# A change to a kernel

A Trainium2 kernel in Tile. Each change is traced through the code before it is run; then its result is given, and at the end why.

## The inputs

From the reference program:

~~~python
D_MODEL = 1024
BATCH = 1
SEQ = 1024
DEPTH = 2
MEM_LEN = 256
EPS = 1e-6
GLA_HEADS = 4
GLA_DV = 96
GLA_DK = 48
GLA_QK = GLA_HEADS * GLA_DK
GLA_WIDTH = GLA_HEADS * GLA_DV
GLA_GATE_RANK = 16
GLA_TAU = 16.0
GLA_CHUNK = 64
CONV_WIDTH = 256
CONV_K = 3
MLA_HEADS = 6
MLA_NOPE = 64
MLA_ROPE = 32
MLA_V = 64
MLA_Q_RANK = 256
MLA_KV_RANK = 256
MLA_WIDTH = MLA_HEADS * MLA_V
ROPE_BASE = 10000.0
Q_BLOCK = 128
D_MIX = GLA_WIDTH + CONV_WIDTH + MLA_WIDTH
MEM_HEADS = 4
MEM_HEAD_DIM = 128
MEM_INNER = MEM_HEADS * MEM_HEAD_DIM
IN_SPLITS = (GLA_QK, GLA_QK, GLA_WIDTH, GLA_GATE_RANK, GLA_WIDTH,
             CONV_WIDTH, CONV_WIDTH, CONV_WIDTH, CONV_WIDTH,
             MLA_Q_RANK, MLA_KV_RANK, MLA_ROPE, MLA_WIDTH)
IN_WIDTH = sum(IN_SPLITS)
kernel_name = 'hybrid_gla_shortconv_mla_memory_trunk'
_drawn_inputs = setup_inputs
def setup_inputs(seed: int = 0) -> dict:
    key = jax.random.key(seed)
    ks = jax.random.split(key, 24)
    f32 = jnp.float32
    def dense(k, fan_in, fan_out):
        return jax.random.normal(k, (DEPTH, fan_in, fan_out), f32) * (fan_in ** -0.5)
    def gain(k, n):
        return 1.0 + 0.02 * jax.random.normal(k, (DEPTH, n), f32)
    x = jax.random.normal(ks[0], (BATCH, SEQ, D_MODEL), f32)
    mem = jax.random.normal(ks[1], (BATCH, MEM_LEN, D_MODEL), f32)
    offset = jax.random.randint(ks[2], (BATCH, 1), 0, 1024, dtype=jnp.int32)
    positions = jnp.arange(SEQ, dtype=jnp.int32)[None, :] + offset
    return {
        'x': x,
        'mem': mem,
        'positions': positions,
        'norm_mix': gain(ks[3], D_MODEL),
        'w_in': dense(ks[4], D_MODEL, IN_WIDTH),
        'gla_w_gate': dense(ks[5], GLA_GATE_RANK, GLA_QK),
        'gla_b_gate': 0.02 * jax.random.normal(ks[6], (DEPTH, GLA_QK), f32),
        'gla_norm': gain(ks[7], GLA_DV),
        'conv_w': jax.random.normal(ks[8], (DEPTH, CONV_K, CONV_WIDTH), f32) * (CONV_K ** -0.5),
        'mla_q_norm': gain(ks[9], MLA_Q_RANK),
        'mla_w_uq': dense(ks[10], MLA_Q_RANK, MLA_HEADS * (MLA_NOPE + MLA_ROPE)),
        'mla_kv_norm': gain(ks[11], MLA_KV_RANK),
        'mla_w_ukv': dense(ks[12], MLA_KV_RANK, MLA_HEADS * (MLA_NOPE + MLA_V)),
        'w_out': dense(ks[13], D_MIX, D_MODEL),
        'norm_xattn': gain(ks[14], D_MODEL),
        'norm_mem': gain(ks[15], D_MODEL),
        'mem_wq': dense(ks[16], D_MODEL, MEM_INNER),
        'mem_wk': dense(ks[17], D_MODEL, MEM_INNER),
        'mem_wv': dense(ks[18], D_MODEL, MEM_INNER),
        'mem_wo': dense(ks[19], MEM_INNER, D_MODEL),
        'norm_final': 1.0 + 0.02 * jax.random.normal(ks[20], (D_MODEL,), f32),
    }
def setup_inputs(seed=0):
    import zlib
    import numpy as np
    out = dict(_drawn_inputs(seed))
    spreads = {}
    factors = {'gla_b_gate': 8.0,
     'gla_norm': 5.538,
     'mla_q_norm': 8.0,
     'mla_kv_norm': 8.0,
     'norm_xattn': 8.0,
     'norm_mem': 8.0,
     'norm_final': 2.95}
    for name, (base, spread) in spreads.items():
        noise = np.random.default_rng([zlib.crc32(name.encode()), seed]).standard_normal(out[name].shape)
        drawn = base * np.exp(spread * noise) if base else spread * noise
        out[name] = __import__('jax').numpy.asarray(drawn.astype(out[name].dtype))
    for name, factor in factors.items():
        out[name] = (out[name] * factor).astype(out[name].dtype)
    return out
~~~

## The kernel

This version passes the check below. Parts that the changes do not touch are left out, as marked.

~~~python
import math
from contextlib import ExitStack
import numpy as np
import concourse.bass as bass
import concourse.tile as tile
from concourse import mybir
from concourse._compat import with_exitstack
F32 = mybir.dt.float32
F32R = mybir.dt.float32r
I32 = mybir.dt.int32
U32 = mybir.dt.uint32
AF = mybir.ActivationFunctionType
ALU = mybir.AluOpType
AX = mybir.AxisListType
P = 128
D = 1024
S = 1024
NT = S // P
KT = D // P
DEPTH = 2
MEM = 256
EPS = 1e-6
DK = 48
DV = 96
CH = 64
NCHUNK = S // CH
TAU = 16.0
HEADS = 6
MHEADS = 4
SCALE = 1.0 / math.sqrt(96)
XSCALE = 1.0 / math.sqrt(128)
NWIN = 25
NEG = -1e30
def weave(*gens):
    live = [[g, n, 0.0] for g, n in gens]
    while live:
        for item in list(live):
            item[2] += item[1]
            while item[2] >= 1.0:
                item[2] -= 1.0
                try:
                    next(item[0])
                except StopIteration:
                    live.remove(item)
                    break
def chain(*gens):
    for g in gens:
        yield from g
def run(g):
    for _ in g:
        pass
BUFS = {"s": 64, "p": 8, "pt": 6, "tq": 1}
BANKS = {"mm": 2, "S": 3, "t": 2, "v": 1}
class Trunk:
    def __init__(self, ctx, tc, A, depth=DEPTH, dbg=None):
        self.tc = tc
        self.nc = tc.nc
        self.A = A
        self.depth = depth
        self.dbg = dbg or {}
        self.cp = ctx.enter_context(tc.tile_pool(name="cp", bufs=1))
        self.sp = ctx.enter_context(tc.tile_pool(name="sp", bufs=1))
        self.wp = ctx.enter_context(tc.tile_pool(name="wp", bufs=1))
        self.mp = ctx.enter_context(tc.tile_pool(name="mp", bufs=1))
        self.dp = ctx.enter_context(tc.tile_pool(name="dp", bufs=1, space=bass.MemoryType.DRAM))
        self.pp = ctx.enter_context(tc.tile_pool(name="pp", bufs=1, space=bass.MemoryType.PSUM))
    def g(self, name, dtype=F32, tag="s", shape=None):
        return self.sp.tile(shape or [P, 512], dtype, tag=tag, bufs=BUFS[tag], name=name)
    def g2(self, name, dtype=F32, tag="s"):
        return [self.g(f"{name}_{c}", dtype, tag) for c in range(2)]
    def parts(self, name):
        return self.g2(name + "_h", F32R), self.g2(name + "_l", F32R)
    def psum(self, tag, name, shape=None):
        return self.pp.tile(shape or [P, 512], F32, tag=tag, bufs=BANKS[tag], name=name)
    def small(self, name, n=4):
        return self.mp.tile([P, n], F32, tag="small", bufs=16, name=name)
    def wload(self, ap, shape, name):
        nc = self.nc
        raw = self.wp.tile(shape, F32, tag="wr", bufs=2, name=name + "_r")
        hi = self.wp.tile(shape, F32R, tag="w", bufs=6, name=name + "_h")
        lo = self.wp.tile(shape, F32R, tag="w", bufs=6, name=name + "_l")
        nc.sync.dma_start(raw, ap)
        n = shape[1]
        nc.scalar.copy(hi, raw)
        step = max(1, n // 2)
        for a in range(0, n, step):
            b = slice(a, a + step)
            self.sub(nc.gpsimd, lo[:, b], raw[:, b], hi[:, b])
        return hi, lo
    def wtile(self, ap, name, k=KT):
        hi, lo = self.wload(ap.rearrange("p (k c) -> p k c", k=k), [P, k, ap.shape[1] // k], name)
        return lambda kk: (hi[:, kk, :], lo[:, kk, :])
    def sub(self, eng, lo, src, hi):
        eng.tensor_tensor(lo, src, hi.bitcast(F32), op=ALU.subtract)
    def mul(self, eng, out, a, b):
        eng.tensor_tensor(out, a, b, op=ALU.mult)
    def split(self, hi, lo, src, g=None, eng=None):
        nc = self.nc
        eng = eng or nc.vector
        if g is None:
            nc.scalar.copy(hi, src)
            self.sub(eng, lo, src, hi)
        else:
            nc.scalar.activation(hi, src, AF.Copy, scale=g)
            nc.vector.scalar_tensor_tensor(lo, src, g, hi.bitcast(F32), op0=ALU.mult, op1=ALU.subtract)
    def setup(self):
        nc, A, cp = self.nc, self.A, self.cp
        self.ident = cp.tile([P, P], F32, name="ident")
        nc.sync.dma_start(self.ident, A["c_ident"])
        self.ones = cp.tile([P, P], F32, name="ones")
        nc.vector.memset(self.ones, 1.0)
        self.eps = cp.tile([P, 1], F32, name="eps")
        nc.vector.memset(self.eps, EPS)
        self.gains = cp.tile([P, A["gains"].shape[1]], F32, name="gains")
        nc.sync.dma_start(self.gains, A["gains"])
    def setup2(self):
        nc, A, cp = self.nc, self.A, self.cp
        self.tri = cp.tile([P, P], F32, name="tri")
        nc.sync.dma_start(self.tri, A["c_tri"])
        self.gmask = cp.tile([P, P], F32, name="gmask")
        nc.sync.dma_start(self.gmask, A["c_gmask"])
        self.cmask = cp.tile([P, 256], F32, name="cmask")
        nc.sync.dma_start(self.cmask, A["c_cmask"])
        self.dup = cp.tile([64, P], F32, name="dup")
        nc.sync.dma_start(self.dup, A["c_dup"])
        self.atb = []
        for i in range(2):
            a = cp.tile([P, 2 * P], F32, name=f"atb{i}")
            nc.gpsimd.memset(a, 0.0)
            self.atb.append(a)
        self.atn = 0
    def gain(self, l, what, i=0):
        off = GOFF[(l, what)] + i
        return self.gains[:, off : off + 1]
    def rope_args(self):
        nc, A, cp = self.nc, self.A, self.cp
        self.te = cp.tile([P, S], F32, name="te")
        self.to = cp.tile([P, S], F32, name="to")
        posi = self.g("posi", I32, "p")
        for c in range(2):
            nc.sync.dma_start(
                posi[64 * c : 64 * c + 64], A["positions"][:, c * 512 : c * 512 + 512].broadcast_to([64, 512])
            )
# ... lines 144 to 151 left out
        for inv, pieces in RED:
            e.tensor_scalar(n, ang, inv, magic, op0=ALU.mult, op1=ALU.add)
            e.tensor_scalar(n, n, -magic, 1.0, op0=ALU.add, op1=ALU.mult)
            for c in pieces:
                e.scalar_tensor_tensor(ang, n, -c, ang, op0=ALU.mult, op1=ALU.add)
        nc.scalar.activation(n, ang, AF.Abs)
        e.tensor_scalar(ang, ang, cb, cc, op0=ALU.mult, op1=ALU.add)
        e.scalar_tensor_tensor(ang, n, ca, ang, op0=ALU.mult, op1=ALU.add)
        pi = float(np.float32(math.pi))
        if pi > math.pi:
# ... lines 162 to 166 left out
    def rope_tables(self):
        nc = self.nc
        for c in range(2):
            cs = slice(c * 512, c * 512 + 512)
            src = self.ang[64 * c : 64 * c + 64]
            nc.scalar.activation(self.te[64:128, cs], src, AF.Sin)
            nc.scalar.activation(self.to[0:64, cs], src, AF.Sin)
        ins = nc.scalar.preload_act_table_set("natural_log_exp_and_others")
        self.tc.keep_in_program_order(ins)
        return ins
    def rstd_half(self, acc, out, n, name, scale=None, tag="mm"):
        nc = self.nc
        ps = self.psum(tag, f"{name}_ms")
        nc.tensor.matmul(ps, self.ones, acc, start=True, stop=True)
        nc.scalar.activation(out, ps, AF.Ln, scale=1.0 / n, bias=self.eps)
        nc.scalar.activation(out, out, AF.Exp, scale=-0.5)
        if scale is not None:
            nc.vector.tensor_scalar(out, out, scale, None, op0=ALU.mult)
    def begin_stream(self, l, what):
        self.xn = []
        self.acc = None
        self.norm_of = (l, what)
    def absorb(self, m, ht, c, name, src=None):
        nc = self.nc
        l, what = self.norm_of
        if c == 0:
            self.xn.append(self.parts(f"{name}_x{m}"))
            if m == 0:
                self.acc = self.g2(f"{name}_acc", tag="p")
        xh, xl = self.xn[m]
        s = ht if src is None else src
        self.split(xh[c], xl[c], s, self.gain(l, what, m))
        if m == 0:
            nc.scalar.activation(self.acc[c], s, AF.Square)
# ... lines 201 to 204 left out
        nc.sync.dma_start(self.hd[m][c], ht)
    def mm3(self, ps, a, b, first, last, **k):
        nc = self.nc
        nc.tensor.matmul(ps, a[0], b[0], start=first, stop=False, **k)
        nc.tensor.matmul(ps, a[0], b[1], start=False, stop=False, **k)
        nc.tensor.matmul(ps, a[1], b[0], start=False, stop=last, **k)
    def proj(self, ps, w, xs, c):
        n = len(xs)
        for k in range(n):
            xh, xl = xs[k]
            self.mm3(ps, w(k), (xh[c], xl[c]), k == 0, k == n - 1)
    def prelude(self):
        nc, A = self.nc, self.A
        self.hd = [[self.dp.tile([P, 512], F32, name=f"hd{m}_{c}") for c in range(2)] for m in range(KT)]
# ... lines 219 to 236 left out
    def mem_prelude(self):
        nc, A = self.nc, self.A
        self.memd = [self.dp.tile([P, 2, MEM], F32, name=f"memd{g}") for g in range(4)]
# ... lines 240 to 267 left out
    def win(self, l, i, name, dst, tags=("mm",)):
        nc = self.nc
        w = self.wtile(self.A["w_in"][l, i], f"win{l}_{i}")
        for c in range(2):
            ps = self.psum(tags[c % len(tags)], f"{name}_ps{c}")
            self.proj(ps, w, self.x1, c)
            nc.vector.tensor_tensor(dst(c), ps, self.R[c], op=ALU.mult)
            yield
    def silu(self, g, name):
        nc = self.nc
        tmp = self.g(name, tag="pt")
        nc.gpsimd.tensor_scalar(tmp, g, -40.0, 3e38, op0=ALU.max, op1=ALU.min)
        nc.scalar.activation(tmp, tmp, AF.Exp, scale=-1.0)
        nc.scalar.activation(tmp, tmp, AF.Ln, bias=1.0)
        nc.scalar.activation(tmp, tmp, AF.Exp, scale=-1.0)
        self.mul(nc.gpsimd, g, g, tmp)
    def gate(self, l, i, dram, name):
        gs = []
        def dst(c):
            gs.append(self.g(f"{name}_{c}", tag="pt"))
            return gs[-1]
        n = 0
        for _ in self.win(l, i, name, dst):
            self.silu(gs[n], f"{name}s_{n}")
            self.nc.sync.dma_start(dram[n], gs[n])
            n += 1
            yield
    def in_qk(self, l, p, tags=(("mm",), ("mm",))):
        self.gq[p] = self.g2(f"gq{l}_{p}")
        yield from self.win(l, 5 * p, f"gq{l}_{p}", lambda c: self.gq[p][c], tags[0])
        self.gk[p] = self.g2(f"gk{l}_{p}")
        yield from self.win(l, 5 * p + 1, f"gk{l}_{p}", lambda c: self.gk[p][c], tags[1])
# ... lines 300 to 316 left out
    def gla_front(self, l, p):
        nc = self.nc
        bias = self.gain(l, "gbias", p)
        dec = self.mp.tile([P, NCHUNK], F32, tag="dec", bufs=2, name=f"dec{l}_{p}")
        self.dec[p] = dec
        q0 = self.gq[p]
# ... lines 323 to 349 left out
    def gla_start(self, l):
        nc = self.nc
        self.dec = [None, None]
        self.wg = self.g(f"wg{l}", shape=[16, 2, P])
        nc.sync.dma_start(self.wg, self.A["w_gate"][l])
        self.glr = self.g2(f"glr{l}")
        for c in range(2):
            nc.vector.tensor_copy(self.glr[c][0:16], self.gq[0][c][0:16])
        self.kr = self.g2(f"kr{l}")
        for c in range(2):
            for dst, (q, r) in enumerate(((0, 64), (1, 0), (1, 0), (0, 64))):
                nc.sync.dma_start(self.kr[c][dst * 16 : dst * 16 + 16], self.gq[q][c][r : r + 16])
    def gla_body(self, l, p):
        nc = self.nc
        q, k, dec = self.gq[p], self.gk[p], self.dec[p]
        Q = None
        st = None
        for t in range(NT):
# ... lines 368 to 400 left out
            for n in range(2):
# ... lines 402 to 406 left out
                Qn = self.mp.tile([P, DV], F32, tag="Q", bufs=3, name=f"Q{l}_{p}_{ci}")
                if Q is None:
                    nc.vector.tensor_copy(Qn, u)
                else:
                    nc.vector.scalar_tensor_tensor(Qn, Q, dec[:, ci - 1 : ci], u, op0=ALU.mult, op1=ALU.add)
                Q = Qn
                st = self.mp.tile([P, DV], F32, tag="st", bufs=5, name=f"st{l}_{p}_{ci}")
                nc.scalar.activation(st, Q, AF.Copy, scale=dec[:, ci : ci + 1])
            o = self.psum("v", f"o{l}_{p}_{t}")
            for h in range(2):
                oc = slice(h * DV, (h + 1) * DV)
                nc.tensor.matmul(
                    o[:, oc], ab[:, h * P : (h + 1) * P], gv[:, (2 * p + h) * DV : (2 * p + h + 1) * DV],
                    start=True, stop=False, skip_group_check=True,
                )
                for n in range(2):
                    if states[n] is None:
                        continue
                    nc.tensor.matmul(
                        o[64 * n : 64 * n + 64, oc],
                        q[h][c][:, (t % 4) * P + 64 * n : (t % 4) * P + 64 * n + 64], states[n],
                        start=False, stop=True, skip_group_check=True,
                    )
            nc.scalar.copy(osb[:, t % 2, :], o[:, 0:192])
            if t % 2 == 1:
                sq = self.g(f"osq{l}_{p}_{t}", tag="p", shape=[P, 2, 192])
                self.mul(nc.gpsimd, sq, osb, osb)
                ms = self.small(f"oms{l}_{p}_{t}", 4)
                nc.vector.tensor_reduce(ms, sq.rearrange("p t (h d) -> p (t h) d", d=DV), axis=AX.X, op=ALU.add)
                nc.scalar.activation(ms, ms, AF.Ln, scale=1.0 / DV, bias=self.eps)
                nc.scalar.activation(ms, ms, AF.Exp, scale=-0.5)
                for j in range(2):
# ... lines 439 to 444 left out
                    )
                    nc.sync.dma_start(self.god[tt][:, 192 * p : 192 * p + 192], ov)
                yield
    def gla_mix(self, l):
        nc = self.nc
        for j in range(2):
            hi, lo = self.parts(f"mix{l}_{3 + j}")
            for c in range(2):
                self.split(hi[c], lo[c], self.cy[j][c], eng=nc.gpsimd)
            self.mix[3 + j] = (hi, lo)
        for c in range(2):
            go = []
            for j in range(4):
                go.append(self.g(f"go{l}_{c}_{j}", shape=[P, 384]))
                nc.sync.dma_start(go[j], self.god[4 * c + j])
            for f in range(3):
                if c == 0:
                    self.mix[f] = self.parts(f"mix{l}_{f}")
                hi, lo = self.mix[f]
                gt = self.g(f"ggl{l}_{f}_{c}", tag="p")
                nc.sync.dma_start(gt, self.ggd[f][c])
                ps = self.psum("t", f"gmps{l}_{f}_{c}")
                for j in range(4):
                    nc.tensor.transpose(ps[:, j * P : (j + 1) * P], go[j][:, f * P : (f + 1) * P], self.ident)
                nc.vector.scalar_tensor_tensor(gt, ps, self.gain(l, "gnorm", f), gt, op0=ALU.mult, op1=ALU.mult)
                self.split(hi[c], lo[c], gt, eng=nc.gpsimd)
                yield
    def conv(self, l, j):
# ... lines 473 to 479 left out
        def dst(name):
            def f(c):
                tmp[c] = self.g(f"{name}{l}_{j}_{c}", tag="pt")
                return tmp[c]
            return f
        w = [self.gain(l, "conv", 2 * k + j) for k in range(3)]
        c = 0
        for _ in self.win(l, base + 1, f"ch{l}_{j}", dst("ch")):
            self.mul(nc.gpsimd, u[c], u[c], tmp[c])
            nc.scalar.activation(y[c], u[c], AF.Copy, scale=w[2])
            for s in (1, 2):
                nc.vector.scalar_tensor_tensor(
                    y[c][:, s:], u[c][:, : 512 - s], w[2 - s], y[c][:, s:], op0=ALU.mult, op1=ALU.add
                )
                if c == 1:
                    nc.vector.scalar_tensor_tensor(
                        y[1][:, :s], u[0][:, 512 - s :], w[2 - s], y[1][:, :s], op0=ALU.mult, op1=ALU.add
                    )
            c += 1
            yield
        c = 0
        for _ in self.win(l, base + 2, f"cb{l}_{j}", dst("cb")):
            self.mul(nc.gpsimd, y[c], y[c], tmp[c])
            c += 1
            yield
        c = 0
        for _ in self.win(l, base + 3, f"cg{l}_{j}", dst("cg")):
            self.silu(tmp[c], f"cgs{l}_{j}_{c}")
            self.mul(nc.gpsimd, y[c], y[c], tmp[c])
            c += 1
            yield
    def latent(self, l, what, base):
        nc = self.nc
        raw = [self.g2(f"{what}{l}_{i}") for i in range(2)]
        acc = self.g2(f"{what}acc{l}", tag="pt")
        for i in range(2):
            c = 0
            for _ in self.win(l, base + i, f"{what}{l}_{i}", lambda c: raw[i][c]):
                if i == 0:
                    nc.scalar.activation(acc[c], raw[i][c], AF.Square)
                else:
                    sq = self.g(f"{what}sq{l}_{c}", tag="pt")
                    nc.scalar.activation(sq, raw[i][c], AF.Square)
                    nc.vector.tensor_tensor(acc[c], acc[c], sq, op=ALU.add)
                c += 1
                yield
        parts = [self.parts(f"{what}p{l}_{i}") for i in range(2)]
        setattr(self, what, parts)
        for c in range(2):
            self.rstd_half(acc[c], acc[c], 256, f"{what}{l}_{c}", tag="S")
            for i in range(2):
                hi, lo = parts[i]
                nc.vector.tensor_tensor(raw[i][c], raw[i][c], acc[c], op=ALU.mult)
                self.split(hi[c], lo[c], raw[i][c], self.gain(l, what, i))
        yield
    def krope(self, l):
        nc = self.nc
        for c in range(2):
            kr = self.kr[c]
            cs = slice(c * 512, c * 512 + 512)
            nc.vector.tensor_tensor(kr[0:64], kr[0:64], self.to[0:64, cs], op=ALU.mult)
            ps = self.psum("t", f"yps{l}_{c}")
            nc.tensor.matmul(ps, self.dup, kr[0:64], start=True, stop=True)
            yh = self.g(f"yh{l}_{c}", F32R, "pt")
            yl = self.g(f"yl{l}_{c}", F32R, "pt")
            nc.scalar.activation(yh, ps, AF.Copy, scale=SCALE)
            nc.vector.scalar_tensor_tensor(yl, ps, SCALE, yh.bitcast(F32), op0=ALU.mult, op1=ALU.subtract)
            for i, t in enumerate((yh, yl)):
                nc.sync.dma_start(self.yd[i][c], t.bitcast(F32))
            yield
    def mla_w(self, l, i):
        hi, lo = self.wload(
            self.A["w_lat"][l, i].rearrange("p (k c) -> p k c", k=2), [P, 2, 384], f"wlat{l}_{i}"
        )
        return lambda k, a, b: (hi[:, k, a:b], lo[:, k, a:b])
    def mla_v(self, l):
        nc = self.nc
        wv = self.mla_w(l, 3)
        self.V = [[None] * 4 for _ in range(3)]
        for t in range(NT):
            if t % 2 == 0:
                for p in range(3):
                    self.V[p][t // 2] = self.g(f"V{l}_{p}_{t}", F32R, shape=[P, 2, 2, P])
            ts = slice((t % 4) * P, (t % 4 + 1) * P)
            ps = self.psum("mm", f"Vps{l}_{t}")
            for k in range(2):
                a = tuple(x[t // 4][:, ts] for x in self.ckv[k])
                self.mm3(ps[:, :384], a, wv(k, 0, 384), k == 0, k == 1)
            for p in range(3):
                v = self.V[p][t // 2][:, t % 2]
                for h in range(2):
                    ho, lo = (0, 64) if h == 0 else (64, 0)
                    src = ps[:, p * P + 64 * h : p * P + 64 * h + 64]
                    nc.scalar.copy(v[:, h, ho : ho + 64], src)
                    nc.vector.tensor_tensor(
                        v[:, h, lo : lo + 64], src, v[:, h, ho : ho + 64].bitcast(F32), op=ALU.subtract
                    )
            yield
    def mla_k(self, l, p):
        nc = self.nc
        ks = [self.parts(f"k{l}_{2 * p + h}") for h in range(2)]
        for c in range(2):
            ps = self.psum("mm", f"kps{l}_{p}_{c}")
            self.proj(ps, lambda k: self.wkn(k, p * P, (p + 1) * P), self.ckv, c)
            for h in range(2):
                hs = slice(64 * h, 64 * h + 64)
                kh, kl = ks[h]
                nc.scalar.activation(kh[c][hs], ps[hs], AF.Copy, scale=SCALE)
                nc.vector.scalar_tensor_tensor(
                    kl[c][hs], ps[hs], SCALE, kh[c][hs].bitcast(F32), op0=ALU.mult, op1=ALU.subtract
                )
                ys = slice(64 - 64 * h, 128 - 64 * h)
                for i in range(2):
                    nc.gpsimd.dma_start(ks[h][i][c][ys], self.yd[i][c][ys])
            yield
        self.kp[2 * p], self.kp[2 * p + 1] = ks
    def mla_q(self, l, h):
        nc = self.nc
        qs = self.parts(f"q{l}_{h}")
        self.qp[h] = qs
        if h % 3 == 0:
            self.wuq = self.mla_w(l, h // 3)
        w = self.wuq
        j = h % 3
        tab = self.te if h % 2 == 0 else self.to
        for c in range(2):
            cs = slice(c * 512, c * 512 + 512)
            ps = self.psum("mm", f"qps{l}_{h}_{c}")
            self.proj(ps, lambda k: w(k, j * P, (j + 1) * P), self.cq, c)
            tq = self.g(f"tq{l}_{h}_{c}", tag="tq")
            nc.vector.tensor_tensor(tq, ps, tab[:, cs], op=ALU.mult)
            self.split(qs[0][c], qs[1][c], tq, eng=nc.gpsimd)
            yield
    def mla_rows(self, l, h, ip):
        nc = self.nc
        qp, kp = self.qp[h], self.kp[h]
        prob = []
        for i in (2 * ip, 2 * ip + 1):
            width = (i + 1) * P
            qs = slice((i % 4) * P, (i % 4 + 1) * P)
            a = (qp[0][i // 4][:, qs], qp[1][i // 4][:, qs])
            nb = (width + 511) // 512
            nm = self.small(f"nm{l}_{h}_{i}", 2)
            sps = []
            for b in range(nb):
                w = min(512, width - b * 512)
                ps = self.psum("S", f"s{l}_{h}_{i}_{b}")
                self.mm3(ps[:, :w], a, (kp[0][b][:, :w], kp[1][b][:, :w]), True, True)
                if b == nb - 1:
                    nc.vector.tensor_tensor(ps[:, w - P : w], ps[:, w - P : w], self.tri, op=ALU.add)
                nc.vector.tensor_reduce(nm[:, b : b + 1], ps[:, :w], axis=AX.X, op=ALU.max, negate=True)
                sps.append((ps, w))
            sm = self.small(f"sm{l}_{h}_{i}", 2)
            if nb == 2:
                nc.vector.tensor_tensor(nm[:, 0:1], nm[:, 0:1], nm[:, 1:2], op=ALU.min)
            pr = []
            for b, (ps, w) in enumerate(sps):
                x = self.g(f"p{l}_{h}_{i}_{b}", tag="p")
                nc.scalar.activation(x[:, :w], ps[:, :w], AF.Exp, bias=nm[:, 0:1], accum_out=sm[:, b : b + 1])
                pr.append(x)
            if nb == 2:
                nc.vector.tensor_tensor(sm[:, 0:1], sm[:, 0:1], sm[:, 1:2], op=ALU.add)
            nc.vector.reciprocal(sm[:, 0:1], sm[:, 0:1])
            for b, (ps, w) in enumerate(sps):
                nc.gpsimd.tensor_scalar(pr[b][:, :w], pr[b][:, :w], sm[:, 0:1], 1.0, op0=ALU.mult, op1=ALU.mult)
            prob.append(pr)
            yield
        self.prob[(h, ip)] = prob
    def mla_tail(self, l, h, ip):
        nc = self.nc
        p, hh = h // 2, h % 2
        nk = 2 * ip + 2
        prob = self.prob.pop((h, ip))
        if hh == 0:
            self.av = self.psum("v" if ip % 2 == 0 else "mm", f"av{l}_{p}_{ip}")
        av = self.av
        ac = hh * 256
        for g in range(nk // 2):
            ps = self.psum("t", f"pt{l}_{h}_{ip}_{g}")
            last = g == nk // 2 - 1
            for j in range(2):
                kt = 2 * g + j
                for qi in range(2):
                    if last and j == 1 and qi == 0:
                        continue
                    nc.tensor.transpose(
                        ps[:, j * 256 + qi * P : j * 256 + qi * P + P],
                        prob[qi][kt // 4][:, (kt % 4) * P : (kt % 4 + 1) * P],
                        self.ident,
                    )
            ph = self.g(f"ph{l}_{h}_{ip}_{g}", F32R, "pt")
            pl = self.g(f"pl{l}_{h}_{ip}_{g}", F32R, "pt")
            for a, b in ((0, 512),) if not last else ((0, 256), (384, 512)):
                self.split(ph[:, a:b], pl[:, a:b], ps[:, a:b])
            for j in range(2):
                kt = 2 * g + j
                q0 = P if (last and j == 1) else 0
                st = self.V[p][kt // 2][:, kt % 2, hh, :]
                for x, part in enumerate((ph, pl)):
                    nc.tensor.matmul(
                        av[:, ac + q0 : ac + 256], st, part[:, j * 256 + q0 : j * 256 + 256],
                        start=(kt == 0 and x == 0), stop=(kt == nk - 1 and x == 1), skip_group_check=True,
                    )
            yield
        if hh == 1:
            c, o = ip // 2, (ip % 2) * 256
            tq = self.g(f"avt{l}_{p}_{ip}", tag="tq", shape=[P, 256])
            for h2 in range(2):
                hs = slice(64 * h2, 64 * h2 + 64)
                xs = slice(64 - 64 * h2, 128 - 64 * h2)
                cols = slice(256 * h2, 256 * h2 + 256)
                nc.scalar.copy(tq[hs], av[xs, cols])
                nc.vector.tensor_tensor(tq[hs], av[hs, cols], tq[hs], op=ALU.add)
            self.mul(nc.gpsimd, tq, tq, self.mgp[c][:, o : o + 256])
            mh, ml = self.mix[5 + p]
            self.split(mh[c][:, o : o + 256], ml[c][:, o : o + 256], tq, eng=nc.gpsimd)
    def mla_pair_begin(self, l, p):
        nc = self.nc
        self.mgp = self.g2(f"mgl{l}_{p}")
        for c in range(2):
            nc.sync.dma_start(self.mgp[c], self.mgd[p][c])
        self.mix[5 + p] = self.parts(f"mix{l}_{5 + p}")
    def mla_qk(self, l, p):
        yield from self.mla_k(l, p)
        for h in (2 * p, 2 * p + 1):
            yield from self.mla_q(l, h)
    def mla(self, l):
        self.kp = [None] * HEADS
        self.qp = [None] * HEADS
        self.prob = {}
        self.wkn = self.mla_w(l, 2)
        yield from self.mla_qk(l, 0)
        units = [(2 * p + h, ip) for p in range(3) for ip in range(4) for h in range(2)]
        yield from self.mla_rows(l, *units[0])
        vg = self.mla_v(l)
        nxt = None
        for n, (h, ip) in enumerate(units):
            p = h // 2
            if n == 0:
                yield from vg
            if (h % 2, ip) == (0, 0):
                self.mla_pair_begin(l, p)
            if (h % 2, ip) == (0, 2) and p < 2:
                nxt = self.mla_qk(l, p + 1)
            if n + 1 < len(units):
                if nxt is not None and units[n + 1][0] // 2 > p:
                    yield from nxt
                    nxt = None
                yield from self.mla_rows(l, *units[n + 1])
            if nxt is not None:
                for _ in range(2):
                    if next(nxt, "end") == "end":
                        nxt = None
                        break
            yield from self.mla_tail(l, h, ip)
    def res_in(self, m, name):
        hr = self.g2(f"{name}{m}", tag="p")
        for c in range(2):
            self.nc.sync.dma_start(hr[c], self.hd[m][c])
        return hr
    def out_tile(self, m, w, xs, name, tags):
        nc = self.nc
        hr = self.res_in(m, name + "r")
        for c in range(2):
            ps = self.psum(tags[c], f"{name}_ps{m}_{c}")
            self.proj(ps, w, xs, c)
            nc.vector.tensor_tensor(hr[c], ps, hr[c], op=ALU.add)
            self.absorb(m, hr[c], c, name)
            yield
    def out_proj(self, l):
        self.begin_stream(l, "xattn")
        for m in range(KT):
            w = self.wtile(self.A["w_out"][l, m], f"wout{l}_{m}")
            yield from self.out_tile(m, w, self.mix, f"op{l}", ("mm", "S"))
    def mem_kv(self, l):
        nc = self.nc
        ng = []
        for g in range(4):
            mt = self.g(f"memTl{l}_{g}", tag="pt", shape=[P, 2, MEM])
            nc.sync.dma_start(mt, self.memd[g])
            hi = self.g(f"mnh{l}_{g}", F32R, shape=[P, 2, MEM])
            lo = self.g(f"mnl{l}_{g}", F32R, shape=[P, 2, MEM])
            for j in range(2):
                k = 2 * g + j
                self.split(hi[:, j], lo[:, j], mt[:, j], self.gain(l, "mem", k), eng=nc.gpsimd)
                ng.append((hi[:, j], lo[:, j]))
        yield
        self.mk, self.mv = [], []
        for h in range(MHEADS):
            w = self.wtile(self.A["w_mem"][l, h], f"wk{l}_{h}")
            ps = self.psum("mm", f"mkps{l}_{h}")
            for k in range(KT):
                self.mm3(ps[:, :MEM], w(k), ng[k], k == 0, k == KT - 1)
            mk = self.g(f"mk{l}_{h}", F32R, shape=[P, 2, MEM])
            self.split(mk[:, 0], mk[:, 1], ps[:, :MEM])
            self.mk.append((mk[:, 0], mk[:, 1]))
            yield
        pss = [self.psum("mm", f"mvps{l}_{t}") for t in range(2)]
        for g in range(4):
            w = self.wtile(self.A["w_mem"][l, 4 + g], f"wvm{l}_{g}", k=2)
            for t in range(2):
                ts = slice(t * P, (t + 1) * P)
                for j in range(2):
                    k = 2 * g + j
                    self.mm3(pss[t], (ng[k][0][:, ts], ng[k][1][:, ts]), w(j), k == 0, k == KT - 1)
            yield
        for t in range(2):
            mv = (self.g(f"mvh{l}_{t}", F32R), self.g(f"mvl{l}_{t}", F32R))
            self.split(mv[0], mv[1], pss[t])
            self.mv.append(mv)
        yield
    def x_q(self, l, h):
        nc = self.nc
        w = self.wtile(self.A["w_mem"][l, 8 + h], f"wq{l}_{h}")
        qs = self.parts(f"xq{l}_{h}")
        self.xq[h] = qs
        for c in range(2):
            ps = self.psum("mm", f"xqps{l}_{h}_{c}")
            self.proj(ps, w, self.x2, c)
            tq = self.g(f"xtq{l}_{h}_{c}", tag="tq")
            nc.vector.tensor_tensor(tq, ps, self.R[c], op=ALU.mult)
            self.split(qs[0][c], qs[1][c], tq, eng=nc.gpsimd)
            yield
    def x_rows(self, l, h, c, tp):
        nc = self.nc
        qp = self.xq[h]
        ps = self.psum("S", f"xs{l}_{h}_{c}_{tp}")
        for j in range(2):
            qs = slice((tp * 2 + j) * P, (tp * 2 + j + 1) * P)
            self.mm3(ps[:, j * MEM : (j + 1) * MEM], (qp[0][c][:, qs], qp[1][c][:, qs]), self.mk[h], True, True)
        nm = self.small(f"xnm{l}_{h}_{c}_{tp}", 2)
        sm = self.small(f"xsm{l}_{h}_{c}_{tp}", 2)
        nc.vector.tensor_reduce(nm, ps.rearrange("p (j m) -> p j m", j=2), axis=AX.X, op=ALU.max, negate=True)
        pr = self.g(f"xp{l}_{h}_{c}_{tp}", tag="p", shape=[P, 2, MEM])
        for j in range(2):
            nc.scalar.activation(
# ... lines 816 to 818 left out
        for j in range(2):
            nc.gpsimd.tensor_scalar(pr[:, j], pr[:, j], sm[:, j : j + 1], 1.0, op0=ALU.mult, op1=ALU.mult)
        self.prob[(h, c, tp)] = pr
        yield
    def x_tail(self, l, h, c, tp):
        nc = self.nc
        pr = self.prob.pop((h, c, tp))
        pt = self.psum("t", f"xpt{l}_{h}_{c}_{tp}")
        for kt in range(2):
            for j in range(2):
                nc.tensor.transpose(
                    pt[:, kt * 256 + j * P : kt * 256 + j * P + P], pr[:, j, kt * P : (kt + 1) * P], self.ident
                )
        ph = self.g(f"xph{l}_{h}_{c}_{tp}", F32R, "pt")
        pl = self.g(f"xpl{l}_{h}_{c}_{tp}", F32R, "pt")
        self.split(ph, pl, pt)
        if tp == 0:
            self.av = self.psum("v", f"xav{l}_{h}_{c}")
        hs = slice(h * P, (h + 1) * P)
        for kt in range(2):
            ks = slice(kt * 256, kt * 256 + 256)
            self.mm3(
                self.av[:, tp * 256 : tp * 256 + 256], (self.mv[kt][0][:, hs], self.mv[kt][1][:, hs]),
# ... lines 842 to 862 left out
    def x_out(self, l):
        self.begin_stream(l + 1, "mix")
        for m in range(KT):
            if m % 2 == 0:
                hi, lo = self.wload(
                    self.A["w_mem"][l, 12 + m // 2].rearrange("p (k c) -> p k c", k=8), [P, 8, P], f"wo{l}_{m}"
                )
            w = lambda k: (hi[:, (m % 2) * 4 + k, :], lo[:, (m % 2) * 4 + k, :])
            yield from self.out_tile(m, w, self.ot, f"xo{l}", ("mm", "S"))
    def x_final(self, l, out):
        nc = self.nc
        hs = []
# ... lines 875 to 922 left out
    def dump(self, key):
        if key in self.dbg:
            for m in range(KT):
                for c in range(2):
                    self.nc.sync.dma_start(
                        self.dbg[key][m * P : (m + 1) * P, c * 512 : c * 512 + 512], self.hd[m][c]
                    )
    def dram(self, name, n, shape):
        return [self.dp.tile(shape, F32, name=f"{name}{i}") for i in range(n)]
# ... lines 932 to 936 left out
        self.yd = [self.dram(f"yd{i}_", 2, [P, 512]) for i in range(2)]
# ... lines 938 to 993 left out
@with_exitstack
def tile_trunk(ctx: ExitStack, tc: tile.TileContext, A, out, depth=DEPTH, dbg=None):
    Trunk(ctx, tc, A, depth, dbg).go(out)
def _gain_layout():
    off, n = {}, 0
    for l in range(DEPTH):
        for what, k in (
            ("mix", 8), ("xattn", 8), ("mem", 8), ("cq", 2), ("ckv", 2),
            ("conv", 6), ("gbias", 2), ("gqs", 2), ("gnorm", 3),
        ):
            off[(l, what)] = n
            n += k
    off["rope"] = n
    n += 4
    return off, n
GOFF, NGAIN = _gain_layout()
def _reduction():
    def pieces(c, bits, count):
        out = []
        for i in range(count - 1):
            e = math.floor(math.log2(c)) - bits + 1
            p = math.floor(c / 2.0**e) * 2.0**e
            out.append(p)
            c -= p
        out.append(float(np.float32(c)))
        return out
    from fractions import Fraction
    two_pi_hi = 2 * math.pi
    steps = []
    big = two_pi_hi * 4096
    steps.append((float(np.float32(1 / big)), pieces(big, 6, 7)))
    steps.append((float(np.float32(1 / two_pi_hi)), pieces(two_pi_hi, 11, 4)))
    return steps
RED = _reduction()
def _columns():
# ... lines 1029 to 1037 left out
    slots = {("gq", 0): o["glr"], ("gq", 1): o["kr"][:16], ("gq", 2): o["kr"][16:]}
    tiles = []
    for p in range(2):
        for w in ("gq", "gk"):
            cols = []
            for h in (2 * p, 2 * p + 1):
                cols += slots.get((w, h), z16) + o[w][h * DK : (h + 1) * DK]
            tiles.append(cols)
        if p == 0:
            tiles += [o["gv"][j * P : (j + 1) * P] for j in range(3)]
    tiles += [o["ggate"][j * P : (j + 1) * P] for j in range(3)]
    for j in range(2):
        for w in ("cc", "ch", "cb", "cgate"):
            tiles.append(o[w][j * P : (j + 1) * P])
    for w in ("cq", "ckv", "mgate"):
        for j in range(len(o[w]) // P):
            tiles.append(o[w][j * P : (j + 1) * P])
    return tiles
def _take(w, cols):
    cols = np.asarray(cols)
    out = np.zeros((w.shape[0], len(cols)), w.dtype)
    out[:, cols >= 0] = w[:, cols[cols >= 0]]
    return out
def _ktile(w):
    k, n = w.shape
    return w.reshape(k // P, P, n).transpose(1, 0, 2).reshape(P, -1)
def layout(i):
    f = lambda n: np.asarray(i[n])
    tiles = _columns()
# ... lines 1067 to 1074 left out
    for l in range(DEPTH):
        q = []
        for h in range(HEADS):
            c = list(range(h * 96, h * 96 + 96))
            nope, x1, x2 = c[:64], c[64:80], c[80:96]
            q += nope + x1 + x2 + x2 + x1 if h % 2 == 0 else x1 + x2 + x2 + x1 + nope
        kn = [h * 128 + d for h in range(HEADS) for d in range(64)]
        v = [h * 128 + 64 + d for h in range(HEADS) for d in range(64)]
        lat.append(
            np.stack([_ktile(uq[l][:, q[:384]]), _ktile(uq[l][:, q[384:]]), _ktile(ukv[l][:, kn]), _ktile(ukv[l][:, v])])
        )
# ... lines 1086 to 1089 left out
    for l in range(DEPTH):
# ... lines 1091 to 1094 left out
        if l < DEPTH - 1:
            for m in range(0, KT, 2):
                b.append(np.concatenate([_ktile(w[:, (m + j) * P : (m + j + 1) * P]) for j in range(2)], axis=1))
        else:
            for nh in range(2):
                for g in range(2):
                    b.append(_ktile(w[g * 256 : (g + 1) * 256, nh * 512 : (nh + 1) * 512]))
        mem.append(np.stack(b))
    a["w_mem"] = np.stack(mem)
    wg = f("gla_w_gate")
# ... lines 1105 to 1115 left out
    for l in range(DEPTH):
        def put(what, cols):
            o = GOFF[(l, what)]
            g[:, o : o + cols.shape[1]] = cols
        put("mix", f("norm_mix")[l].reshape(8, P).T)
        put("xattn", f("norm_xattn")[l].reshape(8, P).T)
        put("mem", f("norm_mem")[l].reshape(8, P).T)
        put("cq", f("mla_q_norm")[l].reshape(2, P).T)
        put("ckv", f("mla_kv_norm")[l].reshape(2, P).T)
        put("conv", f("conv_w")[l].reshape(6, P).T)
        put("gbias", gb[l].T)
        put("gqs", qs)
        put("gnorm", np.concatenate([f("gla_norm")[l]] * 4).reshape(3, P).T)
    inv = (1.0 / (np.float32(10000.0) ** (np.arange(0, 32, 2, dtype=np.float32) / np.float32(32)))).astype(np.float32)
    ro = GOFF["rope"]
    for base in (0, 64):
        for r in range(64):
            p = base + r
            g[p, ro] = inv[r % 16]
            if r < 32:
                g[p, ro + 1 : ro + 4] = (-1.0, 0.0, np.float32(math.pi / 2))
            else:
                g[p, ro + 1 : ro + 4] = (0.0, -1.0 if r < 48 else 1.0, 0.0)
    a["gains"] = g
    a["x"] = f("x")[0]
    a["mem"] = f("mem")[0]
    a["positions"] = f("positions")
    a["norm_final"] = f("norm_final").reshape(1, D)
    a["c_ident"] = np.eye(P, dtype=np.float32)
    t = np.arange(P)
    a["c_tri"] = np.where(t[None, :] <= t[:, None], 0.0, NEG).astype(np.float32)
    same = (t[:, None] // CH == t[None, :] // CH) & (t[:, None] <= t[None, :])
    a["c_gmask"] = same.astype(np.float32)
    cm = np.ones((P, 256), np.float32)
    cm[:, ::CH] = 0.0
    a["c_cmask"] = cm
    dup = np.zeros((64, P), np.float32)
    for r in range(64):
        dup[r, r % 32 :: 32] = 1.0
    a["c_dup"] = dup
    return {n: np.ascontiguousarray(v) for n, v in a.items()}
def kernel(**inputs):
    import concourse.bacc as bacc
    from concourse.bass_utils import run_bass_kernel_spmd
    nc = bacc.Bacc("TRN2", target_bir_lowering=False, num_devices=1)
    arrays, A = {}, {}
    for name, v in layout(inputs).items():
        arrays[f"in_{name}"] = v
        A[name] = nc.dram_tensor(f"in_{name}", v.shape, mybir.dt.from_np(v.dtype), kind="ExternalInput").ap()
    out = nc.dram_tensor("out_0", (S, D), F32, kind="ExternalOutput").ap()
    with tile.TileContext(nc) as tc:
        tile_trunk(tc, A, out)
    r = run_bass_kernel_spmd(nc, [arrays], core_ids=[0])
    return r.results[0]["out_0"].reshape(1, S, D)
~~~

## The check

Each version is built for the chip and then run in the instruction-level simulator with its race detector on. The run must end, and the outputs must be finite and agree with the reference within bounds. A version can fail by a data race, a semaphore race, a deadlock, NaN or inf, wrong values, a read of memory that it has not written, or a refusal by the build. The simulator fills memory that was never written with NaN and refuses most reads of bytes that still belong to an earlier tile. Tile gives a tile its slot at its first write; tiles of one tag take their slots in the order in which the code first writes them, while other ready work may be reordered; a deadlock over slots is found when the kernel is built.

## Change 1, to the kernel above

~~~diff
--- before.py
+++ after.py
@@ -49,7 +49,7 @@
 def run(g):
     for _ in g:
         pass
-BUFS = {"s": 64, "p": 8, "pt": 6, "tq": 1}
+BUFS = {"s": 64, "p": 10, "pt": 4, "tq": 1}
 BANKS = {"mm": 2, "S": 3, "t": 2, "v": 1}
 class Trunk:
     def __init__(self, ctx, tc, A, depth=DEPTH, dbg=None):
@@ -555,25 +555,15 @@
     def mla_v(self, l):
         nc = self.nc
         wv = self.mla_w(l, 3)
-        self.V = [[None] * 4 for _ in range(3)]
+        self.V = []
         for t in range(NT):
-            if t % 2 == 0:
-                for p in range(3):
-                    self.V[p][t // 2] = self.g(f"V{l}_{p}_{t}", F32R, shape=[P, 2, 2, P])
             ts = slice((t % 4) * P, (t % 4 + 1) * P)
             ps = self.psum("mm", f"Vps{l}_{t}")
             for k in range(2):
                 a = tuple(x[t // 4][:, ts] for x in self.ckv[k])
                 self.mm3(ps[:, :384], a, wv(k, 0, 384), k == 0, k == 1)
-            for p in range(3):
-                v = self.V[p][t // 2][:, t % 2]
-                for h in range(2):
-                    ho, lo = (0, 64) if h == 0 else (64, 0)
-                    src = ps[:, p * P + 64 * h : p * P + 64 * h + 64]
-                    nc.scalar.copy(v[:, h, ho : ho + 64], src)
-                    nc.vector.tensor_tensor(
-                        v[:, h, lo : lo + 64], src, v[:, h, ho : ho + 64].bitcast(F32), op=ALU.subtract
-                    )
+            self.V.append(self.g(f"V{l}_{t}", shape=[P, 384]))
+            nc.scalar.copy(self.V[t], ps[:, :384])
             yield
     def mla_k(self, l, p):
         nc = self.nc
@@ -590,7 +580,7 @@
                 )
                 ys = slice(64 - 64 * h, 128 - 64 * h)
                 for i in range(2):
-                    nc.gpsimd.dma_start(ks[h][i][c][ys], self.yd[i][c][ys])
+                    nc.sync.dma_start(ks[h][i][c][ys].bitcast(F32), self.yd[i][c][ys])
             yield
         self.kp[2 * p], self.kp[2 * p + 1] = ks
     def mla_q(self, l, h):
@@ -652,8 +642,10 @@
         prob = self.prob.pop((h, ip))
         if hh == 0:
             self.av = self.psum("v" if ip % 2 == 0 else "mm", f"av{l}_{p}_{ip}")
-        av = self.av
         ac = hh * 256
+        av = self.av[:, ac : ac + 256]
+        own = slice(64 * hh, 64 * hh + 64)
+        other = slice(64 - 64 * hh, 128 - 64 * hh)
         for g in range(nk // 2):
             ps = self.psum("t", f"pt{l}_{h}_{ip}_{g}")
             last = g == nk // 2 - 1
@@ -667,29 +659,31 @@
                         prob[qi][kt // 4][:, (kt % 4) * P : (kt % 4 + 1) * P],
                         self.ident,
                     )
-            ph = self.g(f"ph{l}_{h}_{ip}_{g}", F32R, "pt")
-            pl = self.g(f"pl{l}_{h}_{ip}_{g}", F32R, "pt")
+            pt = self.g(f"ph{l}_{h}_{ip}_{g}", tag="pt")
             for a, b in ((0, 512),) if not last else ((0, 256), (384, 512)):
-                self.split(ph[:, a:b], pl[:, a:b], ps[:, a:b])
+                if (g + ip) % 2 == 0:
+                    nc.scalar.copy(pt[:, a:b], ps[:, a:b])
+                else:
+                    nc.vector.tensor_copy(pt[:, a:b], ps[:, a:b])
             for j in range(2):
                 kt = 2 * g + j
                 q0 = P if (last and j == 1) else 0
-                st = self.V[p][kt // 2][:, kt % 2, hh, :]
-                for x, part in enumerate((ph, pl)):
-                    nc.tensor.matmul(
-                        av[:, ac + q0 : ac + 256], st, part[:, j * 256 + q0 : j * 256 + 256],
-                        start=(kt == 0 and x == 0), stop=(kt == nk - 1 and x == 1), skip_group_check=True,
-                    )
-            yield
+                nc.tensor.matmul(
+                    av[own if j == 0 else other, q0:256], self.V[kt][:, 64 * h : 64 * h + 64],
+                    pt[:, j * 256 + q0 : j * 256 + 256],
+                    start=(g == 0), stop=last, skip_group_check=True,
+                )
+            yield
+        if hh == 0:
+            self.tq = self.g(f"avt{l}_{p}_{ip}", tag="tq", shape=[P, 256])
+        tq = self.tq
+        a = P if ip == 0 else 0
+        if a:
+            nc.scalar.copy(tq[own, :a], av[own, :a])
+        nc.scalar.copy(tq[own, a:], av[other, a:])
+        nc.vector.tensor_tensor(tq[own, a:], av[own, a:], tq[own, a:], op=ALU.add)
         if hh == 1:
             c, o = ip // 2, (ip % 2) * 256
-            tq = self.g(f"avt{l}_{p}_{ip}", tag="tq", shape=[P, 256])
-            for h2 in range(2):
-                hs = slice(64 * h2, 64 * h2 + 64)
-                xs = slice(64 - 64 * h2, 128 - 64 * h2)
-                cols = slice(256 * h2, 256 * h2 + 256)
-                nc.scalar.copy(tq[hs], av[xs, cols])
-                nc.vector.tensor_tensor(tq[hs], av[hs, cols], tq[hs], op=ALU.add)
             self.mul(nc.gpsimd, tq, tq, self.mgp[c][:, o : o + 256])
             mh, ml = self.mix[5 + p]
             self.split(mh[c][:, o : o + 256], ml[c][:, o : o + 256], tq, eng=nc.gpsimd)
@@ -1163,7 +1157,7 @@
         arrays[f"in_{name}"] = v
         A[name] = nc.dram_tensor(f"in_{name}", v.shape, mybir.dt.from_np(v.dtype), kind="ExternalInput").ap()
     out = nc.dram_tensor("out_0", (S, D), F32, kind="ExternalOutput").ap()
-    with tile.TileContext(nc) as tc:
+    with tile.TileContext(nc, schedule_with_timeline_sim=True) as tc:
         tile_trunk(tc, A, out)
     r = run_bass_kernel_spmd(nc, [arrays], core_ids=[0])
     return r.results[0]["out_0"].reshape(1, S, D)
~~~

### Trace

1. The diff, in its order.
   - `BUFS`: tag `p` goes from 8 to 10, `pt` from 6 to 4. `tq` stays at 1 and `s` at 64.
   - `mla_v`: twelve F32R `[P,2,2,P]` tiles become eight F32 `[P,384]` tiles, tag `s`.
   - `mla_k`: the `yd` loads move from the gpsimd queue to sync, and the destination is bitcast to F32.
   - `mla_tail`: `av` becomes a 256-column view. `ph`/`pl` become one F32 `pt`. Matmuls write 64 partitions, `own` for j=0 and `other` for j=1.
   - `mla_tail`, evacuation: `self.tq` is made at hh=0, tag `tq`, and finished at hh=1.
   - `TileContext` gains `schedule_with_timeline_sim=True`.

2. Space. `p` gains two 2 KiB tiles and `pt` loses two: 20 + 8 against 16 + 12 KiB, 28 KiB both ways. The V tiles shrink inside `s`. No growth.

3. V indices. `v = [h * 128 + 64 + d for h ...]` lays head h at columns 64h to 64h+63. `self.V[kt][:, 64 * h : 64 * h + 64]` reads those columns, for h=5 320 to 383 of 384. `self.V.append` runs in t order, so V[kt] is key tile kt. Each is filled by `nc.scalar.copy(self.V[t], ps[:, :384])` over its full width. That closes.

4. Do the accumulation bits hold?
   - For hh=0, ip=0, nk=2, only g=0 runs, with last true. j=0 starts on partitions 0:64, columns 0:256. j=1 starts on 64:128, columns 128:256.
   - The Trainium skill's PSUM page says a starting matmul clears bits over the whole bank in the quadrants it writes. These are quadrants 0-1 and 2-3, so neither clears the other.
   - For ip=2, g runs 0, 1, 2. The last j=1 adds only to columns 128:256, which are already marked.
   - hh=1 starts clear hh=0's bits but not its data, and hh=0's groups come earlier in the code on the same PSUM tile.
   - At ip=0 the unwritten `av[other, :128]` is avoided by `a = P`: `tq[own,:128]` comes from `own` alone. The sums are right.

5. Operand legality. K=128, M=64 with output at partition 0 or 64 is a column tile at a legal start. Both operands are F32. The vector add has one PSUM input, `av[own, a:]`, and one SBUF input. Transposes skip columns 256:384 on the last g; the copies skip them too, and the matmul reads from 384. Nothing unwritten is read.

6. The moved DMA. `yd` holds bits stored from F32R `yh` and `yl` through `t.bitcast(F32)`, so an F32 to F32 copy brings back already rounded values. The skill's DMA page ties casts to the gpsimd queue; with the bitcast the dtypes match, so sync does not cast. Values are unchanged. The Trainium skill does not say whether a builder check objects to an F32 writer of an F32R operand; that stays open and unweighted.

7. Is the single `tq` slot now held across other `tq` users? Before, `avt` was made, filled and read inside the hh=1 block. Now its first write is `nc.scalar.copy(tq[own, :a], ...)`, or the copy after it, in the hh=0 tail, and its last reads are at hh=1. The loop in `mla` for p=0:
   - n at (h=0, ip=2): `nxt = self.mla_qk(l, 1)`; rows(1,2); two `next` calls run `mla_k` c=0 and c=1; tail(0,2) writes `avt{l}_0_2`.
   - n at (h=1, ip=2): rows(0,3); two `next` calls run `mla_q(l, 2)` c=0 and c=1, which create `tq{l}_2_0` and `tq{l}_2_1`, tag `tq`; then tail(1,2).
   
   So `tq{l}_2_0` must wait for `avt{l}_0_2`, whose last readers come later in the code, in tail(1,2).

8. Can tail(1,2) be scheduled ahead of the blocked write? Ready work may be reordered, so the question is whether that tail needs anything behind the blocked write.
   - Its `prob` tiles come from rows(1,2), earlier in the code. `av` at ip=2 is the `v` bank, already held.
   - Its `t` and `pt` tiles do not depend on `mla_q`. In these tags `mla` itself puts nothing between.
   - The two `qps` tiles sit in both `mm` banks; this tail needs no `mm`.
   
   So transposes, matmuls and the two evacuating instructions into `tq[own]` can run.

9. The last readers of `avt` remain: `self.split(mh[c][:, o : o + 256], ml[c]..., tq, eng=nc.gpsimd)`. At ip=2, `c, o = ip // 2, ...` gives c=1, o=0. `mix[5+p]` was made by `self.parts` in `mla_pair_begin`, tag `s`, but a tile takes its slot at its first write. The c=0 tiles were first written at ip=0. The c=1 tiles `mh[1]`, `ml[1]` are first written here, in tail(1,2).

10. Which `s` tiles precede them in code order? `mla_q(l, 2)` runs `self.split(qs[0][c], qs[1][c], tq, ...)` for c=0 and c=1 in the same trip, before tail(1,2). Those `qs` tiles are tag `s` and first written there. First writes of one tag keep code order, so `qs[0][0]` must be written before `mh[1]`, however many of the 64 slots are free.

11. The chain closes on itself:
   - `tq{l}_2_0` waits for the one `tq` slot, held by `avt{l}_0_2`.
   - `avt{l}_0_2` is released after the split that reads it into `mh[1]`/`ml[1]`.
   - That first write in `s` waits for `qs[0][0]`'s first write.
   - `qs[0][0]` is `nc.scalar.copy(hi, src)` from `tq{l}_2_0`.
   
   No instruction in the ring can go first. In the old code the order was `tq{l}_2_0`, `tq{l}_2_1`, then `avt`, so the ring did not exist.

12. Does it depend on hidden weaving? `layers` is left out; work woven in could only add contention. The order inside `mla` is fixed by its own generator. For p=1 the same trip interposes `mla_q(l, 4)`. The timeline flag can change the choice among ready work, but none in this ring is ready.

13. Remaining place: `pt` at 4. A tail now takes one `pt` tile per g instead of two. Users in left-out lines cannot be counted; no verdict rests on that.

14. Weighing. Arithmetic, bits, indices and the DMA come out right. The ring of step 11 occurs in the first layer at p=0, ip=2, and rests on the slot rules, not on timing. The forecast is a slot deadlock, found when the kernel is built.

Verdict before the run: it deadlocks (chance of passing: 8 in 100).

### Result

The version deadlocked.

~~~text
DeadlockException: Deadlock detected!
Tile tq0_2_0_3491 (needed by I-3492, InstTensorTensor from kernel.py::600) is waiting for a slot of tag 'tq' of pool 'sp' (bufs=1); all of that tag's slots are held by avt0_0_2_3433.
Tile wout0_1_h_4964 (needed by I-4967, InstTensorCopy from kernel.py::84) is waiting for a slot of tag 'w' of pool 'wp' (bufs=6); all of that tag's slots are held by wlat0_1_h_3587, wlat0_1_l_3588, wlat0_2_h_2919, wlat0_2_l_2920, wout0_0_h_4887, wout0_0_l_4888.
Tile wout0_3_r_5121 (needed by I-5124, InstDMACopy from kernel.py::82) is waiting for a slot of tag 'wr' of pool 'wp' (bufs=2); all of that tag's slots are held by wout0_1_r_4963, wout0_2_r_5042.
Tile qps0_3_0_3593 (needed by I-3594, InstMatmult from kernel.py::208) is waiting for a slot of tag 'mm' of pool 'pp' (bufs=2); all of that tag's slots are held by qps0_2_0_3484, qps0_2_1_3495.
Tile pt0_1_3_2_3697 (needed by I-3698, InstMatmult from kernel.py::657) is waiting for a slot of tag 't' of pool 'pp' (bufs=2); all of that tag's slots are held by pt0_1_3_0_3679, pt0_1_3_1_3688.
Tile ph0_1_3_0_3684 (needed by I-3685, InstTensorCopy from kernel.py::667) is waiting for a slot of tag 'pt' of pool 'sp' (bufs=4); all of that tag's slots are held by ph0_0_3_0_3621, ph0_0_3_1_3630, ph0_0_3_2_3639, ph0_0_3_3_3647.
If the tiles on a line above must be live at the same time, raise bufs= for their tag or give some of them another tag.
  line 1160, in kernel: with tile.TileContext(nc, schedule_with_timeline_sim=True) as tc:
~~~

## Trying a fix

Step 11 found it: line 1 names `tq0_2_0_3491`, wanted by I-3492, behind `avt0_0_2_3433` in the only `tq` slot. A second slot opens the ring. Its 2 KiB come from `p`, whose 9 still exceed the passing 8, so the early evacuation stays.

~~~diff
--- before.py
+++ after.py
@@ -50,5 +50,5 @@
     for _ in g:
         pass
-BUFS = {"s": 64, "p": 10, "pt": 4, "tq": 1}
+BUFS = {"s": 64, "p": 9, "pt": 4, "tq": 2}
 BANKS = {"mm": 2, "S": 3, "t": 2, "v": 1}
 class Trunk:
~~~

While `avt0_0_2` keeps one slot, `tq0_2_0` and then `tq0_2_1` pass through the other; `qs` is written, `mh[1]` follows and `avt` is freed. The same holds for p=1. The three tags still total 30 KiB with `tq`: 18 + 8 + 4. Remaining risks are `pt` at 4 under left-out users, and the `bitcast(F32)` DMA writing F32R operands, which a later check may refuse; both weigh moderately. Chance of passing: 77 in 100.

The patched version passed the check.

The run confirms that two `tq` slots cure the deadlock, and that the check accepts the F32 `bitcast` DMA and `pt` at 4, left-out users included; the patched version was not run on a chip. In tag `tq` the patch adds no order. It gives up one of the two slots the change added to `p`; no run shows whether that trade is needed for space. The early evacuation stays because the patch leaves `mla_tail` alone; the count of `p` has no part in that. No other printed line needs the same repair.

## Why change 1 failed

The check's text gives one half of the deciding rule: tiles of one tag are first written in code order. The other half is that a slot stays taken until its tile's last use; the message shows it at work, with `avt0_0_2_3433` holding the only `tq` slot. The order within tag `s` is read from the code, since no message line names that tag. The passing kernel was protected because `avt` was created inside `if hh == 1:`, after both `tq` tiles of the next pair's first head.

On a chip. The build stops while the instructions are being ordered, so no program exists and nothing reaches a chip.

The trace in hindsight. The forecast was right, by the cause the message reports. Steps 7 to 11 decided it, and they hold. Step 8's `qps` tiles in both `mm` banks match the message. Steps 9 and 10, the order within `s`, are supported by the printed lines but not named by the message. Step 12's weaving and step 13's other `pt` users rest on left-out lines. The deadlock alone left step 6's builder doubt about the F32 bitcast open; the patched version keeps that line and passed, so no builder check refused it. It also keeps the new arithmetic and `pt` at 4, so the pass bears out step 14's reading of values, bits and indices.

To carry over. When a tile's first write moves earlier while its last read stays, list every tile of that tag first written in between, across generator steps. Where the tag's slots cannot hold them all, check whether any remaining use of the old tile needs work behind the waiting tile, be it through data, through a slot or, as here, through the order of first writes in another tag.
